# Retention/GLA pair thread: score matmuls and output matmuls of both heads issued together, with a wait for two free PSUM banks and one more work buffer

A Trainium2 kernel in Tile, reviewed for correctness before it was run.

## The reference

~~~python
import math
import jax, jax.numpy as jnp
from jax import lax
import numpy as np
D_MODEL = 2048
BATCH = 1
SEQ = 256
DEPTH = 2
DEC_BATCH = 8
DEC_SEQ = 4
PAST_LEN = 2048
PAGE_SIZE = 128
N_META = 16
CONV_K = 4
CHUNK = 64
MIX_W = D_MODEL
GROUP_W = MIX_W // 4
N_HEADS_GRP = 4
HEAD_V = GROUP_W // N_HEADS_GRP
DN_DK = HEAD_V
GLA_DK = HEAD_V // 2
RET_DK = HEAD_V // 2
GLA_RANK = 16
GLA_TAU = 16
LRU_BLOCKS = N_HEADS_GRP
LRU_C = 8
ROPE_BASE = 10000.0
EPS = 1e-6
DN_QKV_W = 3 * N_HEADS_GRP * DN_DK
IN_SIZES = (DN_QKV_W, N_HEADS_GRP, N_HEADS_GRP, GROUP_W,
            N_HEADS_GRP * GLA_DK, N_HEADS_GRP * GLA_DK, GROUP_W, GLA_RANK,
            N_HEADS_GRP * RET_DK, N_HEADS_GRP * RET_DK, GROUP_W, MIX_W)
IN_W = sum(IN_SIZES)
kernel_name = 'hymba_delta_lru_gla_retention_step'
def rms_norm(x, w=None):
    xf = x.astype(jnp.float32)
    y = xf * lax.rsqrt(jnp.mean(xf * xf, axis=-1, keepdims=True) + EPS)
    if w is not None:
        y = y * w.astype(jnp.float32)
    return y.astype(x.dtype)
def l2_normalize(x):
    return x * lax.rsqrt(jnp.sum(x * x, axis=-1, keepdims=True) + EPS)
def split_last(x, sizes):
    outs, off = [], 0
    for s in sizes:
        outs.append(x[..., off:off + s])
        off += s
    return outs
def causal_conv(x, buf, w):
    xp = jnp.concatenate([buf, x], axis=1)
    y = lax.conv_general_dilated(xp, w[:, None, :], window_strides=(1,), padding='VALID',
                                 dimension_numbers=('NWC', 'WIO', 'NWC'),
                                 feature_group_count=x.shape[-1])
    return y, xp[:, -(CONV_K - 1):]
def rotary(x, pos):
    half = x.shape[-1] // 2
    freqs = ROPE_BASE ** (-jnp.arange(half, dtype=jnp.float32) / half)
    ang = pos.astype(jnp.float32)[:, None] * freqs
    cos, sin = jnp.cos(ang)[None, :, None, :], jnp.sin(ang)[None, :, None, :]
    x1, x2 = x[..., :half], x[..., half:]
    return jnp.concatenate([x1 * cos - x2 * sin, x2 * cos + x1 * sin], axis=-1)
def to_chunks(x, c):
    b, l = x.shape[:2]
    return jnp.moveaxis(x.reshape(b, l // c, c, *x.shape[2:]), 1, 0)
def from_chunks(y):
    y = jnp.moveaxis(y, 0, 1)
    return y.reshape(y.shape[0], -1, *y.shape[3:])
def run_pieces(scan_fn, arrays, s0, pieces):
    outs, s = [], s0
    for start, stop, c in pieces:
        o, s = scan_fn(*[a[:, start:stop] for a in arrays], s, c)
        outs.append(o)
    return jnp.concatenate(outs, axis=1), s
def delta_chunk_scan(q, k, v, beta, g, s0, c):
    dv = v.shape[-1]
    incl = jnp.tril(jnp.ones((c, c), dtype=bool))
    strict = jnp.tril(jnp.ones((c, c), dtype=bool), -1)
    eye = jnp.eye(c, dtype=jnp.float32)
    def step(s, inp):
        qc, kc, vc, bc, gc = inp
        gcum = jnp.moveaxis(jnp.cumsum(gc, axis=1), 1, 2)
        decay = jnp.exp(jnp.where(incl, gcum[..., :, None] - gcum[..., None, :], -jnp.inf))
        kb = kc * bc[..., None]
        a = jnp.where(strict, jnp.einsum('bihk,bjhk->bhij', kb, kc) * decay, 0.0)
        rhs = jnp.concatenate([jnp.moveaxis(vc * bc[..., None], 1, 2),
                               jnp.moveaxis(kb, 1, 2) * jnp.exp(gcum)[..., None]], axis=-1)
        sol = lax.linalg.triangular_solve(a + eye, rhs, left_side=True, lower=True)
        u, w = sol[..., :dv], sol[..., dv:]
        v_new = u - jnp.einsum('bhik,bhkv->bhiv', w, s)
        attn = jnp.einsum('bihk,bjhk->bhij', qc, kc) * decay
        o = (jnp.einsum('bihk,bhi,bhkv->bihv', qc, jnp.exp(gcum), s)
             + jnp.einsum('bhij,bhjv->bihv', attn, v_new))
        g_last = gcum[..., -1]
        s_new = (s * jnp.exp(g_last)[..., None, None]
                 + jnp.einsum('bjhk,bhj,bhjv->bhkv', kc, jnp.exp(g_last[..., None] - gcum), v_new))
        return s_new, o
    s, o = lax.scan(step, s0, tuple(to_chunks(t, c) for t in (q, k, v, beta, g)))
    return from_chunks(o), s
def gla_chunk_scan(q, k, v, lg, s0, c):
    incl = jnp.tril(jnp.ones((c, c), dtype=bool))
    def step(s, inp):
        qc, kc, vc, lc = inp
        b = jnp.cumsum(lc, axis=1)
        rel = jnp.exp(jnp.where(incl[None, :, :, None, None], b[:, :, None] - b[:, None, :], -jnp.inf))
        attn = jnp.einsum('bihk,bjhk,bijhk->bhij', qc, kc, rel)
        o = (jnp.einsum('bihk,bhkv->bihv', qc * jnp.exp(b), s)
             + jnp.einsum('bhij,bjhv->bihv', attn, vc))
        b_last = b[:, -1]
        s_new = (s * jnp.exp(b_last)[..., None]
                 + jnp.einsum('bjhk,bjhv->bhkv', kc * jnp.exp(b_last[:, None] - b), vc))
        return s_new, o
    s, o = lax.scan(step, s0, tuple(to_chunks(t, c) for t in (q, k, v, lg)))
    return from_chunks(o), s
def retention_chunk_scan(q, k, v, s0, c, log_gamma):
    pos = jnp.arange(c, dtype=jnp.float32)
    rel = pos[:, None] - pos[None, :]
    intra = jnp.where(rel >= 0, jnp.exp(log_gamma[:, None, None] * jnp.maximum(rel, 0.0)), 0.0)
    from_state = jnp.exp(log_gamma[:, None] * (pos + 1.0))
    to_state = jnp.exp(log_gamma[:, None] * (c - 1.0 - pos))
    chunk_decay = jnp.exp(log_gamma * c)
    def step(s, inp):
        qc, kc, vc = inp
        attn = jnp.einsum('bihk,bjhk->bhij', qc, kc) * intra
        o = (jnp.einsum('bihk,hi,bhkv->bihv', qc, from_state, s)
             + jnp.einsum('bhij,bjhv->bihv', attn, vc))
        s_new = s * chunk_decay[:, None, None] + jnp.einsum('bjhk,hj,bjhv->bhkv', kc, to_state, vc)
        return s_new, o
    s, o = lax.scan(step, s0, tuple(to_chunks(t, c) for t in (q, k, v)))
    return from_chunks(o), s
def rg_lru(x, h0, wa, ba, wx, bx, lam):
    bsz, l, w = x.shape
    xb = x.reshape(bsz, l, LRU_BLOCKS, w // LRU_BLOCKS)
    r = jax.nn.sigmoid(jnp.einsum('blnc,ncd->blnd', xb, wa).reshape(bsz, l, w) + ba)
    i = jax.nn.sigmoid(jnp.einsum('blnc,ncd->blnd', xb, wx).reshape(bsz, l, w) + bx)
    log_a = -LRU_C * r * jax.nn.softplus(-lam)
    a = jnp.exp(log_a)
    b = jnp.sqrt(-jnp.expm1(2.0 * log_a)) * (i * x)
    b = b.at[:, 0].add(a[:, 0] * h0)
    def combine(left, right):
        return (left[0] * right[0], right[0] * left[1] + right[1])
    _, h = lax.associative_scan(combine, (a, b), axis=1)
    return h, h[:, -1]
def hybrid_layer(x, pos, pieces, s_delta, buf_delta, h_lru, buf_lru, s_gla, s_ret, lp):
    f32 = jnp.float32
    bsz, l, _ = x.shape
    nh = N_HEADS_GRP
    proj = jnp.einsum('bld,de->ble', rms_norm(x, lp['norm']), lp['w_in']).astype(f32)
    (qkv_a, alpha_a, beta_a, x_b, q_c, k_c, v_c, r_c, q_d, k_d, v_d, gate) = split_last(proj, IN_SIZES)
    qkv_a, new_buf_delta = causal_conv(qkv_a, buf_delta.astype(f32), lp['conv_a'].astype(f32))
    qkv_a = jax.nn.silu(qkv_a).reshape(bsz, l, 3, nh, DN_DK)
    q_a = l2_normalize(qkv_a[:, :, 0]) * (DN_DK ** -0.5)
    k_a = l2_normalize(qkv_a[:, :, 1])
    v_a = qkv_a[:, :, 2]
    beta = jax.nn.sigmoid(beta_a)
    g = -jnp.exp(lp['a_log'].astype(f32)) * jax.nn.softplus(alpha_a + lp['dt_bias'].astype(f32))
    o_a, new_s_delta = run_pieces(delta_chunk_scan, (q_a, k_a, v_a, beta, g), s_delta.astype(f32), pieces)
    o_a = rms_norm(o_a, lp['norm_a']).reshape(bsz, l, GROUP_W)
    x_b, new_buf_lru = causal_conv(x_b, buf_lru.astype(f32), lp['conv_b'].astype(f32))
    x_b = x_b + lp['conv_b_bias'].astype(f32)
    o_b, new_h_lru = rg_lru(x_b, h_lru.astype(f32), lp['lru_wa'].astype(f32), lp['lru_ba'].astype(f32),
                           lp['lru_wx'].astype(f32), lp['lru_bx'].astype(f32), lp['lru_lambda'].astype(f32))
    q_c = q_c.reshape(bsz, l, nh, GLA_DK) * (GLA_DK ** -0.5)
    k_c = k_c.reshape(bsz, l, nh, GLA_DK)
    v_c = v_c.reshape(bsz, l, nh, HEAD_V)
    lg_c = jax.nn.log_sigmoid(r_c @ lp['gla_w2'].astype(f32) + lp['gla_b2'].astype(f32))
    lg_c = lg_c.reshape(bsz, l, nh, GLA_DK) / GLA_TAU
    o_c, new_s_gla = run_pieces(gla_chunk_scan, (q_c, k_c, v_c, lg_c), s_gla.astype(f32), pieces)
    o_c = rms_norm(o_c, lp['norm_c']).reshape(bsz, l, GROUP_W)
    q_d = rotary(q_d.reshape(bsz, l, nh, RET_DK), pos)
    k_d = rotary(k_d.reshape(bsz, l, nh, RET_DK), pos) * (RET_DK ** -0.5)
    v_d = v_d.reshape(bsz, l, nh, HEAD_V)
    log_gamma = jnp.log(1.0 - 2.0 ** (-5.0 - jnp.arange(nh, dtype=f32)))
    ret_fn = lambda q, k, v, s, c: retention_chunk_scan(q, k, v, s, c, log_gamma)
    o_d, new_s_ret = run_pieces(ret_fn, (q_d, k_d, v_d), s_ret.astype(f32), pieces)
    o_d = rms_norm(o_d).reshape(bsz, l, GROUP_W)
    mixed = jnp.concatenate([o_a, o_b, o_c, o_d], axis=-1) * jax.nn.silu(gate)
    y = x + jnp.einsum('ble,ed->bld', mixed.astype(x.dtype), lp['w_out'])
    return y, (new_s_delta, new_buf_delta, new_h_lru, new_buf_lru, new_s_gla, new_s_ret)
def setup_inputs(seed: int = 0) -> dict:
    key = jax.random.key(seed)
    ks = jax.random.split(key, 32)
    f32 = jnp.float32
    nh = N_HEADS_GRP
    bw = GROUP_W // LRU_BLOCKS
    def nrm(k, shape, s):
        return s * jax.random.normal(k, shape, f32)
    a_log = jnp.log(jax.random.uniform(ks[10], (DEPTH, nh), f32, 1.0, 16.0))
    dt = jnp.exp(jax.random.uniform(ks[11], (DEPTH, nh), f32, math.log(1e-3), math.log(0.1)))
    dt_bias = dt + jnp.log(-jnp.expm1(-dt))
    a0 = jax.random.uniform(ks[12], (DEPTH, GROUP_W), f32, 0.9, 0.999) ** (1.0 / LRU_C)
    lru_lambda = jnp.log(a0) - jnp.log1p(-a0)
    return {
        'x_prompt': nrm(ks[0], (BATCH, SEQ, D_MODEL), 1.0),
        'x_sample': nrm(ks[1], (DEC_BATCH, DEC_SEQ, D_MODEL), 1.0),
        'state_delta': nrm(ks[2], (DEPTH, DEC_BATCH, nh, DN_DK, HEAD_V), 0.1),
        'state_delta_conv': nrm(ks[3], (DEPTH, DEC_BATCH, CONV_K - 1, DN_QKV_W), 1.0),
        'state_lru': nrm(ks[4], (DEPTH, DEC_BATCH, GROUP_W), 0.5),
        'state_lru_conv': nrm(ks[5], (DEPTH, DEC_BATCH, CONV_K - 1, GROUP_W), 1.0),
        'state_gla': nrm(ks[6], (DEPTH, DEC_BATCH, nh, GLA_DK, HEAD_V), 0.5),
        'state_ret': nrm(ks[7], (DEPTH, DEC_BATCH, nh, RET_DK, HEAD_V), 0.5),
        'meta_tokens': nrm(ks[8], (N_META, D_MODEL), 1.0),
        'norm_w': 1.0 + nrm(ks[9], (DEPTH, D_MODEL), 0.01),
        'w_in': nrm(ks[13], (DEPTH, D_MODEL, IN_W), D_MODEL ** -0.5),
        'conv_a': nrm(ks[14], (DEPTH, CONV_K, DN_QKV_W), CONV_K ** -0.5),
        'a_log': a_log,
        'dt_bias': dt_bias,
        'norm_a': 1.0 + nrm(ks[15], (DEPTH, HEAD_V), 0.01),
        'conv_b': nrm(ks[16], (DEPTH, CONV_K, GROUP_W), CONV_K ** -0.5),
        'conv_b_bias': nrm(ks[17], (DEPTH, GROUP_W), 0.01),
        'lru_wa': nrm(ks[18], (DEPTH, LRU_BLOCKS, bw, bw), bw ** -0.5),
        'lru_ba': nrm(ks[19], (DEPTH, GROUP_W), 0.01),
        'lru_wx': nrm(ks[20], (DEPTH, LRU_BLOCKS, bw, bw), bw ** -0.5),
        'lru_bx': nrm(ks[21], (DEPTH, GROUP_W), 0.01),
        'lru_lambda': lru_lambda,
        'gla_w2': nrm(ks[22], (DEPTH, GLA_RANK, nh * GLA_DK), GLA_RANK ** -0.5),
        'gla_b2': nrm(ks[23], (DEPTH, nh * GLA_DK), 0.01),
        'norm_c': 1.0 + nrm(ks[24], (DEPTH, HEAD_V), 0.01),
        'w_out': nrm(ks[25], (DEPTH, MIX_W, D_MODEL), 0.5 * MIX_W ** -0.5),
        'final_norm': 1.0 + nrm(ks[26], (D_MODEL,), 0.01),
    }
def reference(x_prompt, x_sample, state_delta, state_delta_conv, state_lru, state_lru_conv, state_gla,
              state_ret, meta_tokens, norm_w, w_in, conv_a, a_log, dt_bias, norm_a, conv_b, conv_b_bias,
              lru_wa, lru_ba, lru_wx, lru_bx, lru_lambda, gla_w2, gla_b2, norm_c, w_out, final_norm):
    f32 = jnp.float32
    nh = N_HEADS_GRP
    bp, lp_len = x_prompt.shape[0], x_prompt.shape[1]
    ls = x_sample.shape[1]
    meta = jnp.broadcast_to(meta_tokens[None].astype(x_prompt.dtype), (bp, N_META, D_MODEL))
    hp = jnp.concatenate([meta, x_prompt], axis=1)
    hs = x_sample
    pos_p = jnp.arange(N_META + lp_len)
    pos_s = PAST_LEN + jnp.arange(ls)
    pieces_p = ((0, N_META, N_META), (N_META, N_META + lp_len, math.gcd(lp_len, CHUNK)))
    pieces_s = ((0, ls, math.gcd(ls, CHUNK)),)
    p_states, s_states = [], []
    for layer in range(DEPTH):
        lp = {'norm': norm_w[layer], 'w_in': w_in[layer], 'conv_a': conv_a[layer], 'a_log': a_log[layer],
              'dt_bias': dt_bias[layer], 'norm_a': norm_a[layer], 'conv_b': conv_b[layer],
              'conv_b_bias': conv_b_bias[layer], 'lru_wa': lru_wa[layer], 'lru_ba': lru_ba[layer],
              'lru_wx': lru_wx[layer], 'lru_bx': lru_bx[layer], 'lru_lambda': lru_lambda[layer],
              'gla_w2': gla_w2[layer], 'gla_b2': gla_b2[layer], 'norm_c': norm_c[layer], 'w_out': w_out[layer]}
        hp, st_p = hybrid_layer(
            hp, pos_p, pieces_p,
            jnp.zeros((bp, nh, DN_DK, HEAD_V), f32), jnp.zeros((bp, CONV_K - 1, DN_QKV_W), f32),
            jnp.zeros((bp, GROUP_W), f32), jnp.zeros((bp, CONV_K - 1, GROUP_W), f32),
            jnp.zeros((bp, nh, GLA_DK, HEAD_V), f32), jnp.zeros((bp, nh, RET_DK, HEAD_V), f32), lp)
        hs, st_s = hybrid_layer(
            hs, pos_s, pieces_s, state_delta[layer], state_delta_conv[layer], state_lru[layer],
            state_lru_conv[layer], state_gla[layer], state_ret[layer], lp)
        p_states.append(st_p)
        s_states.append(st_s)
    p_delta, p_delta_conv, p_lru, p_lru_conv, p_gla, p_ret = [
        jnp.stack([st[i] for st in p_states]) for i in range(6)]
    s_delta, s_delta_conv, s_lru, s_lru_conv, s_gla, s_ret = [
        jnp.stack([st[i] for st in s_states]) for i in range(6)]
    y_prompt = rms_norm(hp, final_norm)[:, N_META:]
    y_sample = rms_norm(hs, final_norm)
    return (y_prompt, y_sample, p_delta, p_delta_conv, p_lru, p_lru_conv, p_gla, p_ret,
            s_delta, s_delta_conv, s_lru, s_lru_conv, s_gla, s_ret)
_drawn_inputs = setup_inputs
def setup_inputs(seed=0):
    import zlib
    import numpy as np
    out = dict(_drawn_inputs(seed))
    spreads = {}
    factors = {'norm_w': 3.353,
     'norm_a': 26.902,
     'lru_ba': 37.971,
     'lru_bx': 24.512,
     'gla_b2': 8.0,
     'norm_c': 30.2,
     'final_norm': 33.612,
     'conv_b_bias': 3.678}
    for name, (base, spread) in spreads.items():
        noise = np.random.default_rng([zlib.crc32(name.encode()), seed]).standard_normal(out[name].shape)
        drawn = base * np.exp(spread * noise) if base else spread * noise
        out[name] = __import__('jax').numpy.asarray(drawn.astype(out[name].dtype))
    for name, factor in factors.items():
        out[name] = (out[name] * factor).astype(out[name].dtype)
    return out
~~~

## The kernel before

This version passed the check below.

Parts that the change does not touch are left out, as marked.

~~~python
import math
from contextlib import ExitStack
import numpy as np
import concourse.bass as bass
import concourse.tile as tile
from concourse import mybir
from concourse._compat import with_exitstack
F32 = mybir.dt.float32
F32R = mybir.dt.float32r
U8 = mybir.dt.uint8
AF = mybir.ActivationFunctionType
ALU = mybir.AluOpType
PSUM = bass.MemoryType.PSUM
DRAM = bass.MemoryType.DRAM
L = 2
T = 304
TP = 272
KT = 16
NM = 16
NIN = 49
CH = [(0, 128), (128, 128), (256, 48)]
LEVELS = [64, 32, 16, 8, 4, 2, 1]
LN = {64: 256, 32: 256, 16: 256, 8: 272, 4: 272, 2: 304, 1: 304}
MLEV = [16, 8, 4, 2, 1]
# ... lines 25 to 38 left out
KU = 4
HB = 4
RB = 4
NH = KT // KU
NW = 16
NN = 20
NS9 = 5
KEEP = 5
LATE = 19
RETIRE = 32
HOLD = 24
BACKLOG = 2
QUEUE = 3
MARGIN = 0.2
SLACK = 0.4
SLICED = ("levm", "cst", "par", "bufs", "cvo", "o", "xs")
BIG = ("xh", "xl", "xf")
FT = 4
PARTS = (slice(0, 1), slice(1, KU))
WARM = 10
LAG = 4
SMALL = 5
SERIAL = True
FREE = 1
LOADK = 2
POLL = 1
CSTU = 9
SPARE = 6
GATES = [4, 5, 6, 7, 0, 1, 8, 9, 10, 11, 12, 13, 14, 15, 2, 3]
ORDER = tile_order()
# ... lines 69 to 73 left out
PC = {}
# ... lines 75 to 81 left out
NPAR = _n + 16
CC = {}
# ... lines 84 to 87 left out
NCST = _n
# ... lines 89 to 97 left out
def constants():
# ... lines 99 to 106 left out
    D = np.zeros((128, 4, T), f)
    FS = np.zeros((128, 2, T), f)
    TS = np.zeros((128, 3, 4), f)
    rm = np.ones((128, T), f)
    for ci, (c0, n) in enumerate(CH):
        for j in range(n):
            sj, pj = seq_of(ci, j)
# ... lines 114 to 119 left out
            for i in range(j, n):
# ... lines 121 to 124 left out
                for h in range(4):
                    D[j, h, c0 + i] = f(0.125) * np.exp(f(lg[h] * f(pi - pj)))
                for k, s in enumerate(MLEV):
                    if pi // (2 * s) == pj // (2 * s) and pj % (2 * s) < s <= pi % (2 * s):
                        lev[j, k, 32 * ci + i % 64 // (2 * s) * s + i % s] = 1
# ... lines 130 to 135 left out
    put("m8", m8)
    so, st = np.zeros((128, 96), f), np.zeros((128, 128), f)
    for j in range(48):
        for u in range(2):
            so[slot(u, j), 48 * u + j] = 1
        st[j, slot(0, j)] = 1
    put("so", so)
    sm = np.zeros((128, 96), f)
    for g in range(4):
# ... lines 145 to 149 left out
    pos = np.concatenate([np.arange(TP), np.tile(2048 + np.arange(4), 8)]).astype(f)
# ... lines 151 to 156 left out
    for h in range(4):
        for k, n in enumerate((128, 16, 4)):
            dec[64 * (h % 2):64 * (h % 2) + 64, h // 2, k] = np.exp(f(lg[h] * f(n)))
    put("dec", dec.reshape(128, -1))
# ... lines 161 to 177 left out
class Clocks:
    def __init__(self):
        self.t = dict.fromkeys("PAVGSD", 0.0)
        self.wrote, self.read, self.slot = {}, {}, {}
        self.turn = {}
        self.ready = 0.0
        self.last = ""
# ... lines 185 to 187 left out
    def key(self, ap):
        n = ap.tensor.name
        n = self.slot.get(n, n)
        if n.split("_")[0] in BIG:
            return n, ap.offset % (KT * T) // T
        return (n, ap.offset) if n.split("_")[0] in SLICED else n
    def seen(self, table, k, kind="-"):
        end, by = table.get(k, (0.0, kind))
        return end if by == kind else end + 0.1
    def free(self, ap):
        k = self.key(ap)
        return max(self.seen(self.wrote, k), self.seen(self.read, k))
    def settled(self, ap):
        return self.seen(self.wrote, self.key(ap)) + SLACK <= self.pe
    def op(self, kind, cost, outs, ins):
        outs, ins = [self.key(x) for x in outs], [self.key(x) for x in ins]
        own = kind if kind not in "SG" else ""
        start = max([self.t[kind]] + [self.seen(self.wrote, k, own) for k in ins] +
                    [self.seen(self.wrote, k, kind) for k in outs if kind != "S" or self.wrote.get(k, "  ")[1] != "S"] +
                    [self.seen(self.read, k, own) for k in outs])
        if kind == "P" and cost < 0.2 and outs[0][:4] == "main" and self.last != "main":
            cost += 0.06
        if kind == "P":
            self.last = outs[0][:4]
        if kind == "S":
            self.t["S"] = start + 0.48
            self.t["D"] = max(self.t["D"], start + 1.13) + cost
            end = self.t["D"] + 0.9
        else:
            self.t[kind] = end = start + cost
        for k in ins:
            if self.read.get(k, (0.0, ""))[0] < end:
                self.read[k] = end, kind
        for k in outs:
            self.wrote[k] = end, kind
        self.ready = max(self.ready, end + MARGIN)
def size(ap):
    n = 1
# ... lines 226 to 228 left out
def price(kind, name, n, ap, cols):
    if kind == "P":
        rate = 0.0009 if name == "transpose" else 0.00167 if cols is None else 0.000425
        return max(0.05, n * rate) * (0.3 if ap.shape[0] == 32 else 1)
    if kind == "A":
        return 0.1 + 0.00083 * n + 0.08 * cols
    if kind == "V":
        return 0.08 + 0.00104 * n + 0.05 * cols
    if kind == "S":
        return max(0.05, ap.shape[0] * n * 4 / 3.6e5) * (2 if ap.shape[-1] == 32 else 1)
    if name == "memset":
        return 0.04 + 0.0009 * n
# ... lines 241 to 245 left out
class Engine:
    def __init__(self, real, kind, clocks):
        self.real, self.kind, self.clocks = real, kind, clocks
    def __getattr__(self, name):
        f = getattr(self.real, name)
        def call(*a, **k):
            r = f(*a, **k)
            aps = [x for x in a if hasattr(x, "tensor")]
            out = k["out"] if "out" in k else aps.pop(0)
            ins = aps + [v for q, v in k.items() if q != "out" and hasattr(v, "tensor")]
            cols = None if self.kind == "P" else sum(size(x) == 1 for x in ins)
            if self.kind == "P" and ins[0].dtype == F32R:
                cols = 1
            self.clocks.op(self.kind, price(self.kind, name, size(out), out, cols), [out], ins)
            return r
        return call
class Threads:
    def __init__(self, clocks):
        self.live, self.clocks = [], clocks
    def add(self, g, first=False, tag=None):
        t = [g, self.clocks.ready, tag]
        self.live.insert(0, t) if first else self.live.append(t)
    def poll(self, slack=BACKLOG):
        c = self.clocks
        for t in list(self.live):
            if t[1] > c.pe or max(c.t["A"], c.t["V"]) > c.pe + slack or not self.banks(t[2]):
                continue
            c.ready = 0.0
            try:
                next(t[0])
                t[1] = c.ready
            except StopIteration:
                self.live.remove(t)
    def banks(self, tag):
        c = self.clocks
        return tag is None or all(max(c.seen(c.wrote, k), c.seen(c.read, k)) <= c.pe for k in
                                  (f"{tag}{(c.turn.get(tag, -1) + 1 + i) % 3}" for i in range(FREE)))
    def idle(self):
        self.clocks.t["P"] += 0.2
        self.poll()
@with_exitstack
def trunk(ctx: ExitStack, tc: tile.TileContext, I, O):
    nc = tc.nc
    clk = Clocks()
    pe, act, dve, pool, sp = (Engine(e, k, clk) for e, k in ((nc.tensor, "P"), (nc.scalar, "A"), (nc.vector, "V"),
                                                             (nc.gpsimd, "G"), (nc.sync, "S")))
    mul, add, sub = ALU.mult, ALU.add, ALU.subtract
    table = [None]
    SETS = {AF.Exp: ("natural_log_exp_and_others",), AF.Ln: ("natural_log_exp_and_others",),
            AF.Silu: ("silu_and_others",), AF.Sigmoid: ("sigmoid_and_others",),
            AF.Tanh: ("sigmoid_and_others", "silu_and_others")}
    def tables(func):
        want = SETS.get(func)
        if want and table[0] not in want:
            nc.scalar.preload_act_table_set(want[0])
            clk.t["A"] += 1.3
            table[0] = want[0]
    def activ(out, in_, func, **kw):
        tables(func)
        act.activation(out, in_, func, **kw)
    def store(out, in_):
        r = clk.ready
        sp.dma_start(out=out, in_=in_)
        clk.ready = r
    def put(out, in_):
        r = clk.ready
        while clk.t["S"] > clk.pe + QUEUE:
            clk.ready = 0.0
            yield
        clk.ready = max(clk.ready, r)
        store(out, in_)
    def settled(*bs):
        while not all(clk.settled(b) for b in bs):
            yield
    one = ctx.enter_context(tc.tile_pool(name="one", bufs=1))
    wp = ctx.enter_context(tc.tile_pool(name="wp", bufs=3))
    two = ctx.enter_context(tc.tile_pool(name="two", bufs=2))
    pm = ctx.enter_context(tc.tile_pool(name="pm", bufs=2, space=PSUM))
    pb = ctx.enter_context(tc.tile_pool(name="pb", bufs=3, space=PSUM))
    dr = ctx.enter_context(tc.tile_pool(name="dr", bufs=1, space=DRAM))
    ctx.enter_context(tc.manual_schedule())
    cst = one.tile([128, NCST], F32, name="cst")
    par = one.tile([128, NPAR], F32, name="par")
    levm = one.tile([128, len(MLEV), 88], U8, name="levm")
    ones = one.tile([128, 128], F32, name="ones")
    onesr = one.tile([128, 128], F32R, name="onesr")
    eps = one.tile([128, 4], F32, name="eps")
    def C(name, a=0, n=1):
        return cst[:, CC[name] + a:CC[name] + a + n]
    def PA(name, l, a=0, n=1):
        k = PC[name, l] if (name, l) in PC else PC[name]
        return par[:, k + a:k + a + n]
    ident = C("id", 0, 128)
    xh = one.tile([128, KT, T], F32R, name="xh", tag="xh")
    xl = one.tile([128, KT, T], F32R, name="xl")
    rstd = one.tile([128, T], F32, name="rstd")
    ssq = one.tile([128, T], F32, name="ssq")
    bufs = one.tile([128, 16, 24], F32, name="bufs")
    cvo = one.tile([128, 16, 27], F32, name="cvo")
    lst = one.tile([128, L, 4, 8], F32, name="lst")
    lso = one.tile([128, 4, 9], F32, name="lso")
    col = one.tile([128, 4, 3, 4], F32, name="col")
    coef = one.tile([128, 1], F32, name="coef")
    nlam = one.tile([128, 8], F32, name="nlam")
    glP = {}
    zk = [one.tile([128, 320], F32, name=f"zk{i}") for i in range(2)]
    zq = [one.tile([128, 2, 152], F32, name=f"zq{i}") for i in range(2)]
    lx = {k: one.tile([128, 288], F32, name=f"lx{k}") for k in "dgr"}
    tails = {k: one.tile([16, 128], F32, name=f"ktb{k}") for k in "gr"}
    els = one.tile([128, 12], F32, name="els")
    diag = one.tile([128, 6], F32, name="diag")
    o_dram = dr.tile([128, KT, T], F32, name="o_dram")
    xs_dram = dr.tile([128, KT, T], F32, name="xs_dram")
    scr_rows = [dr.tile([8, T], F32, name=f"rows{l}") for l in range(L)]
    tags = {}
    def fixed(tag, shape, dtype=F32):
        t = one.tile(shape, dtype, name=tag, tag=tag)
# ... lines 363 to 379 left out
    def lend(old):
        spare.clear()
        lent.clear()
        for i in range(2 * KT):
            b = place(i, F32)
            lent[b.tensor.name] = i // 2
            spare.append([max([clk.pe] + [clk.free(t) for t in old]), b])
    def ripe(q):
        return [x for x in q if x[0] <= clk.pe]
    def choose(wide):
# ... lines 390 to 393 left out
        n = ripe(narrows)
        if m and (at["e"] < LATE or not n):
            return spare, sorted(m, key=lambda x: -lent[x[1].tensor.name])
        return (narrows, n) if n else (wides, w if len(w) > (KEEP if waits[0] < 20 else 0) else [])
    def take(n=1, wide=False):
        r = []
        while len(r) < n:
            q, c = choose(wide)
            if c:
# ... lines 403 to 407 left out
    waits = [0]
    def take_now(wide=False):
        waits[0] = 0
        for _ in range(600):
# ... lines 412 to 415 left out
            waits[0] += 1
            bg.idle()
        raise RuntimeError("no buffer")
    def give(*bs):
# ... lines 420 to 422 left out
    def claim(kt):
        i = GATES.index(kt)
        bs = [x for x in ripe(spare) if lent[x[1].tensor.name] == i]
        if len(bs) < 2:
            return False
        for x in bs:
            spare.remove(x)
        mh[kt], ml[kt] = place(2 * i, F32R), place(2 * i + 1, F32R)
        return True
    def take9():
        while not ripe(S9s):
            yield
        x = min(ripe(S9s), key=lambda x: x[0])
        S9s.remove(x)
        return x[1]
    def give9(*bs):
        S9s.extend([clk.free(b), b] for b in bs)
    turn = clk.turn
    def spin(t, tag, n):
        turn[tag] = (turn.get(tag, -1) + 1) % n
        clk.slot[t.tensor.name] = f"{tag}{turn[tag]}"
        return t
    def pt(tag):
        return spin(pb.tile([128, 512], F32, tag=tag, name=tag), tag, 3)
    def pmain():
        return spin(pm.tile([128, 512], F32, tag="main", name="main"), "main", 2)
# ... lines 449 to 454 left out
    def load(u, to=KU):
# ... lines 456 to 458 left out
        if u == 0:
            if u not in raws:
                raws[u] = spin(wp.tile([128, KU, 128], F32, tag="raw", name="raw", bufs=RB), "raw", RB)
# ... lines 462 to 464 left out
        raws[u] = spin(wp.tile([128, KU, 128], F32, tag="raw", name="raw", bufs=RB), "raw", RB)
        store(raws[u], (I["w_in"][l, e - 1] if ph == "in" else I["w_out"][l, e])[:, KU * q:KU * q + KU, :])
    def split(u):
# ... lines 468 to 470 left out
        his[u] = spin(wp.tile([128, KU, 128], F32R, tag="hi", name="hi", bufs=HB), "hi", HB)
        los[u] = spin(wp.tile([128, KU, 128], F32R, tag="lo", name="lo", bufs=HB), "lo", HB)
# ... lines 473 to 488 left out
    def x_split(l, kt, x):
        nw = PA("nw", l, kt)
        activ(xh[:, kt, :], x, AF.Copy, scale=nw)
        dve.scalar_tensor_tensor(xl[:, kt, :], x, nw, xh[:, kt, :].bitcast(F32), op0=mul, op1=sub)
    def squares(kt, x, sq=None, last=False):
        a = ssq[:, T - x.shape[-1]:]
        if kt == 0:
# ... lines 496 to 541 left out
    def evac_conv(l, i, ps, c0):
# ... lines 543 to 545 left out
        ct = spin(two.tile([128, 332], F32, tag="ct", name="ct", bufs=3), "ct", 3)
# ... lines 547 to 555 left out
    def conv_taps(l, i, ct, out):
        yield
        sv = seqs(ct)
        acc = spin(two.tile([128, 332], F32, tag="acc", name="acc"), "acc", 2)
# ... lines 560 to 582 left out
    def rows_thread(l):
# ... lines 584 to 593 left out
        R = slice(0, 64)
# ... lines 595 to 716 left out
    def totals(tag, sq):
# ... lines 718 to 720 left out
        hi, lo = (spin(two.tile([128, T], F32R, tag=k, name=k, bufs=1), k, 1) for k in ("hq", "lq"))
# ... lines 722 to 729 left out
        return ps
    def o_norm(tag, l, kt, ot, sq, wcol, scale, bias, lnscale):
        ps = yield from totals(tag, sq[:, :T])
        activ(sq[:, :T], ps[:, :T], AF.Ln, scale=scale, bias=bias)
# ... lines 734 to 741 left out
    LNC = math.log(128.0 ** -0.5)
    def delta_thread(l, p, tag):
        hs = (2 * p, 2 * p + 1)
        yield from need(("rows", l))
        dk = dr.tile([20, 1024], F32, tag="dk", name="dk", bufs=4)
        dx = dr.tile([20, 1024], F32, tag="dx", name="dx", bufs=4)
        K, Q, V, KN, VB, KTL, Eb, AT, qe, egl = ({} for _ in range(10))
        yield from need(*[("conv", l, k + h) for h in hs for k in (0, 4, 8)])
        GB = yield from take(2)
        BB = yield from take(2, True)
# ... lines 752 to 759 left out
        KN = dict(enumerate((yield from take(2, True))))
# ... lines 761 to 779 left out
        for h in range(2):
# ... lines 781 to 792 left out
            egl[h] = one.tile([128, 11], F32, tag=f"egl{p}{h}", name="egl")
# ... lines 794 to 805 left out
        BM = BB
# ... lines 807 to 849 left out
        XB = yield from take(1, True)
# ... lines 851 to 860 left out
        UF = dict(enumerate((yield from take(2, True))))
        MS = yield from take(1, True)
# ... lines 863 to 957 left out
        LQ, SL, R = {}, {}, {}
# ... lines 959 to 968 left out
        for h in range(2):
# ... lines 970 to 977 left out
            spots(lx["d"], 0, slice(0, 128), KN[h])
            spots(lx["d"], 1, slice(0, 128), qe[h])
            give(KN[h])
            yield
# ... lines 982 to 985 left out
        for h in range(2):
            ps = pt(tag)
            pe.matmul(ps[:, :128], uf[h][0:48, 2, :], ch(VB[h], 2, 48), start=True, stop=False)
            pe.matmul(ps[:, :128], SL[h][:, 128:256], SL[h][:, 0:128], start=False, stop=True)
            activ(ch(VN[h], 2, 48), ps[:48, :128], AF.Copy)
            hi_lo(R[h][:, 128:256], ps[:, :128], 96)
            give(UF[h], VB[h])
            yield
        for h in range(2):
            lq, sel = LQ[h], SL[h]
            advance(tag, S9[h], 0, 1, [(slice(0, 128), lq[0:16, 0:128], ch(VN[h], 2, 16))])
            give(KTL[h])
            yield
            ps = pt(tag)
            pe.matmul(ps[:, 0:128], ch(VN[h], 0), AT[h][:, 0:128], start=True, stop=True)
            pe.matmul(ps[:, 128:256], SS[h][:, 0:128], qe[h][:, 128:256], start=True, stop=False)
            pe.matmul(ps[:, 128:256], ch(VN[h], 1), AT[h][:, 128:256], start=False, stop=True)
            pe.matmul(ps[:, 256:304], sel[:, 0:128], C("so", 48, 48), start=True, stop=False)
            pe.matmul(ps[:, 256:304], ch(VN[h], 2, 48), AT[h][0:48, 256:304], start=False, stop=True)
            activ(sel[:, :T], ps[:, :T], AF.Copy)
            activ(lq[:, :T], ps[:, :T], AF.Square, scale=math.sqrt(1e6 / 16384.0))
            give(SS[h], AT[h], qe[h], VN[h])
            yield
            pool.tensor_add(lq[:, :T], lq[:, :T], Q[h][:, :T])
            give(Q[h])
            yield
            yield from o_norm(tag, l, hs[h], sel, lq, PA("na", l), 1e-6, eps[:, 1:2], eps[:, 2:3])
            give(lq)
        for h in range(2):
# ... lines 1015 to 1017 left out
            for b in (0, 4):
                advance(tag, S9[h], 1 + b, 4, [(slice(0, 128), R[h][:, 0:128], vm[:, b:b + 4, :])])
            give(recast(R[h], F32))
            give9(recast(vm, F32))
# ... lines 1022 to 1026 left out
    def lru_thread(l, tag):
# ... lines 1028 to 1031 left out
        x = [got.pop(("conv", l, 12 + n)) for n in range(4)]
        activ(nlam[:, 0:4], PA("lam", l, 0, 4), AF.Abs)
        activ(nlam[:, 0:4], nlam[:, 0:4], AF.Exp, scale=-1.0)
        activ(nlam[:, 0:4], nlam[:, 0:4], AF.Ln, bias=1.0)
        activ(nlam[:, 4:8], PA("lam", l, 0, 4), AF.Relu, scale=-1.0)
        yield
        dve.tensor_add(nlam[:, 0:4], nlam[:, 0:4], nlam[:, 4:8])
# ... lines 1039 to 1042 left out
        for n in range(4):
            r[n], i[n] = yield from take(2)
            ps1, ps2 = pt(tag), pt(tag)
            pe.matmul(ps1[:, :T], wlru[:, n, 0], x[n][:, :T], start=True, stop=True)
            pe.matmul(ps2[:, :T], wlru[:, n, 1], x[n][:, :T], start=True, stop=True)
            activ(r[n][:, :T], ps1[:, :T], AF.Sigmoid, bias=PA("lba", l, n))
            activ(i[n][:, :T], ps2[:, :T], AF.Sigmoid, bias=PA("lbx", l, n))
            if n:
                pool.tensor_mul(x[n - 1][:, :T], x[n - 1][:, :T], i[n - 1][:, :T])
# ... lines 1052 to 1063 left out
        for n in range(4):
            t[n] = yield from take()
            activ(t[n][:, :T], r[n][:, :T], AF.Square)
            if n % 2:
                yield
# ... lines 1069 to 1072 left out
        for n in range(4):
            activ(i[n][:, :T], i[n][:, :T], AF.Ln, bias=eps[:, 3:4])
            activ(i[n][:, :T], i[n][:, :T], AF.Exp, scale=0.5)
            pool.tensor_mul(t[n][:, 0:8], r[n][:, TP:T:4], lst[:, l, n, :])
# ... lines 1077 to 1095 left out
    def pair_thread(l, p, m, tag):
# ... lines 1097 to 1100 left out
        if m == "r":
            tab = yield from take(2)
            tb = yield from take9()
            tq = tb.rearrange("p a b -> p (a b)")
            yield from put(tq[:, :3 * T], I["ret"][p][:, :3 * T])
            for h in range(2):
                yield from put(tab[h][:, :T], I["ret"][p][:, (3 + h) * T:(4 + h) * T])
            cos, sin, fs = (tq[:, k * T:k * T + T] for k in range(3))
        yield from need((m + "k", l, p))
# ... lines 1110 to 1117 left out
        Q, K = got.pop((m + "q", l, p)), got.pop((m + "k", l, p))
        V = [got.pop((m + "v", l, 2 * p + h)) for h in range(2)]
        S9 = yield from take9()
        yield from put(S9[:, 1:9, :], I["s_gla" if m == "g" else "s_ret"][l, p])
        qe = yield from take()
        kt = (yield from take()) if m == "g" else None
        AT = yield from take(2)
        VT = yield from take(2, True)
        if m == "g":
            P_ = glP[p][:, :T]
            activ(qe[:, :T], P_, AF.Exp, scale=-1.0 / 16)
            dve.tensor_scalar(els[:, 0:2], P_[:, 127:256:128], -1.0 / 16, None, op0=mul)
            dve.tensor_scalar(els[:, 2:11], P_[:, 271:304:4], -1.0 / 16, None, op0=mul)
            dve.tensor_sub(fours(kt), fours(P_), fours(P_)[:, :, 3:4].to_broadcast([128, 8, 4]))
            pool.memset(K[:, T:384], 0.0)
            yield
            for k, (c0, n) in enumerate(((0, 128), (128, 128), (256, 16))):
                activ(kt[:, c0:c0 + n], P_[:, c0:c0 + n], AF.Exp, scale=1.0 / 16, bias=els[:, k:k + 1])
            activ(kt[:, TP:T], kt[:, TP:T], AF.Exp, scale=1.0 / 16)
            pool.tensor_mul(qe[:, :T], qe[:, :T], Q[:, :T])
            E = yield from take()
            pool.tensor_mul(E[:, :T], K[:, :T], Q[:, :T])
            yield
            activ(els[:, 0:11], els[:, 0:11], AF.Exp)
        else:
            yield from settled(tb, *tab)
            for t, s in zip((Q, K), sw):
                pool.tensor_mul(t[:, :T], t[:, :T], cos)
                dve.tensor_mul(s[:, :T], s[:, :T], sin)
            yield
            for t, s in zip((Q, K), sw):
                dve.tensor_add(t[:, :T], t[:, :T], s[:, :T])
            pool.memset(K[:, T:384], 0.0)
            give(*sw)
            yield
            pool.tensor_mul(qe[:, :T], Q[:, :T], fs)
        for h in range(2):
            pool.memset(VT[h][:, 256:384], 0.0)
        yield
        if m == "g":
            ps2 = pt(tag)
            for c, (c0, n) in enumerate(CH):
                pe.matmul(ps2[:n, 2 * c:2 * c + 2], E[:, c0:c0 + n], C("hs", 0, 2), start=True, stop=True)
            activ(diag[:, 0:4], ps2[:, 0:4], AF.Copy)
            activ(diag[0:48, 4:6], ps2[0:48, 4:6], AF.Copy)
            give(E)
        for h in range(2):
            r = slice(64 * h, 64 * h + 64)
            ps = pt(tag)
            ps2 = pt(tag) if m == "r" else None
            for c, (c0, n) in enumerate(CH):
                pe.transpose(ps[:n, 128 * c:128 * c + 128], V[h][:, c0:c0 + n], ident)
                if m == "r":
                    pe.matmul(ps2[:, c0:c0 + n], K[r, 128 * c:128 * c + 128], Q[r, c0:c0 + n], start=True, stop=True)
            activ(VT[h][:, 0:256], ps[:, 0:256], AF.Copy)
            activ(VT[h][:48, 256:384], ps[:48, 256:384], AF.Copy)
            if m == "g":
                for c, (c0, n) in enumerate(CH):
                    activ(AT[h][:, c0:c0 + n], ident[:, 0:n], AF.Copy, scale=diag[:, 2 * c + h:2 * c + h + 1])
            else:
                dve.tensor_mul(AT[h][:, :T], ps2[:, :T], tab[h][:, :T])
            copies(V[0][:, 64 * h:], V[h], 4)
            yield
        if m == "r":
            give(*tab)
            give9(tb)
        else:
            D = yield from take()
            E = yield from take()
            stage = {}
            def prep(k, part):
                s = LEVELS[k]
                n = LN[s]
                nb = n // (2 * s)
                d = (D, E)[k % 2]
                vw = lambda t: t[:, :n].rearrange("p (b u s) -> p b u s", u=2, s=s)
                if part == 0:
                    ref = vw(P_)[:, :, 0, s - 1:s].to_broadcast([128, nb, s])
                    dve.tensor_sub(vw(d)[:, :, 0, :], vw(P_)[:, :, 0, :], ref)
                    dve.tensor_sub(vw(d)[:, :, 1, :], ref, vw(P_)[:, :, 1, :])
                elif part == 1:
                    activ(d[:, :n], d[:, :n], AF.Exp, scale=1.0 / 16)
                else:
                    pool.tensor_mul(vw(zk[k % 2])[:, :, 0, :], vw(d)[:, :, 0, :], vw(K)[:, :, 0, :])
                    for h in range(2):
                        r = slice(64 * h, 64 * h + 64)
                        dve.tensor_mul(zq[k % 2][r, h, :n // 2].rearrange("p (b s) -> p b s", s=s),
                                       vw(d)[r, :, 1, :], vw(Q)[r, :, 1, :])
            def gram(k):
                s = LEVELS[k]
                n = LN[s]
                Z, Y = zk[k % 2], zq[k % 2]
                ps = pt(tag)
                late = lambda h, a, w: ps[:, 152 * h + a:152 * h + a + w]
                for c0 in range(0, n, 128):
                    for b in (0,) if s == 64 or c0 == 256 else (0, 64):
                        a, w = c0 // 2 + b // 2, min(max(32, s), (n - c0) // 2)
                        o = ps[b:b + 64, 0:304].rearrange("p (h a) -> p h a", h=2)[:, :, a:a + w]
                        pe.matmul(o, Z[:, c0 + b:c0 + b + 64], Y[:, :, a:a + w], start=True, stop=True)
                if s >= 32:
                    for a in range(0, 128, 2 * s):
                        v = lambda t, x: t[a:a + s].rearrange("p (c i) -> p c i", c=2)[:, :, x:x + s]
                        for h in range(2):
                            activ(v(AT[h][:, 0:256], a + s), v(late(h, 0, 128), a // 2), AF.Copy)
                    return
                lev = lambda t, c: t.rearrange("p (c k s) -> p c k s", c=c, s=s)
                for h in range(2):
                    for b in (0, 64):
                        r = slice(b, b + 64)
                        o = AT[h][r, 0:256].rearrange("p (c k u s) -> p c k u s", c=2, u=2, s=s)
                        o = o[:, :, b // (2 * s):(b + 64) // (2 * s), 1, :]
                        x = late(h, 0, 128)[r].rearrange("p (c x) -> p c x", c=2)[:, :, b // 2:b // 2 + 32]
                        dve.copy_predicated(o, lev(levm[r, MLEV.index(s), 0:64], 2),
                                            x.rearrange("p c (k s) -> p c k s", s=s))
                    if n > 256:
                        r, w = slice(0, 64), (n - 256) // 2
                        o = AT[h][r, 256:n].rearrange("p (k u s) -> p k u s", u=2, s=s)[:, :, 1, :]
                        dve.copy_predicated(o, lev(levm[r, MLEV.index(s), 64:64 + w], 1)[:, 0],
                                            lev(late(h, 128, w)[r], 1)[:, 0])
# ... lines 1237 to 1248 left out
        KTL = yield from take()
        R = yield from take(2)
        R = [recast(x, F32R) for x in R]
        ps, ps2 = pt(tag), pt(tag)
        for c in range(2):
            pe.transpose(ps[:, 128 * c:128 * c + 128], K[:, 128 * c:128 * c + 128], ident)
        pe.transpose(ps[0:16, 256:384], K[:, 256:TP], ident)
        for b in range(2):
            for h in range(2):
                pe.transpose(ps2[:, 256 * h + 128 * b:256 * h + 128 * b + 128], V[h][:, 128 * b:128 * b + 128], ident)
        if m == "g":
            activ(KTL[:, 0:256], ps[:, 0:256], AF.Copy)
# ... lines 1261 to 1269 left out
        for b in range(2):
            hm = C("hs", 0, 2)[:, :, None].to_broadcast([128, 2, 64])
            v, k = ps2[:, 128 * b:128 * b + 128], ps2[:, 256 + 128 * b:384 + 128 * b]
            sc = C("T4", p) if m == "r" else None
            if sc is None:
# ... lines 1275 to 1277 left out
            for h in range(2):
                r, own = slice(64 * h + 32, 64 * h + 64), slice(64 * h, 64 * h + 64)
                if sc is None:
                    dve.tensor_sub(R[b][r, own], k[r, own], R[b][r, own].bitcast(F32))
                else:
                    dve.scalar_tensor_tensor(R[b][r, own], k[r, own], sc[r], R[b][r, own].bitcast(F32),
                                             op0=mul, op1=sub)
            activ(R[b][:, 128:256], v, AF.Copy)
            dve.scalar_tensor_tensor(R[b][:, 128:256], R[b][:, 128:256].bitcast(F32), C("um", 0), v,
                                     op0=mul, op1=add)
        for h in range(2):
            spots(lx[m], h, slice(64 * h, 64 * h + 64), qe)
        give(*V, K, Q)
        if m == "g":
            give(kt)
        SS = yield from take()
        yield
        ps = pt(tag)
        for c in range(2):
            for h in range(2):
                b = 128 * c + 64 * h
                pe.matmul(ps[64 * h:64 * h + 64, 128 * c:128 * c + 128], KTL[:, b:b + 64],
                          VT[h][:, 128 * c:128 * c + 128], start=True, stop=True)
        activ(SS[:, 0:128], ps[:, 0:128], AF.Copy)
        yield
        d1 = els[:, 1:2] if m == "g" else C("dec", 3 * p)
        dve.scalar_tensor_tensor(S9[:, 0, :], SS[:, 0:128], d1, ps[:, 128:256], op0=mul, op1=add)
        give(KTL)
        yield
        sel = yield from take()
        yield from settled(S9)
        pr = reads(tag, lx[m], S9)
        activ(sel[:, 0:128], pr, AF.Copy)
        if m == "g":
            pool.tensor_mul(S9, S9, els[:, 2:11, None].to_broadcast([128, 9, 128]))
        else:
            pool.tensor_scalar(S9[:, 0, :], S9[:, 0, :], C("dec", 3 * p + 1), None, op0=mul)
            pool.tensor_scalar(S9[:, 1:9, :], S9[:, 1:9, :], C("dec", 3 * p + 2), None, op0=mul)
        yield
        sq = yield from take()
        for h in range(2):
            r = slice(64 * h, 64 * h + 64)
            rs = slice(64 * h, 64 * h + 48)
            ps = pt(tag)
            pe.matmul(ps[:, 0:128], VT[h][:, 0:128], AT[h][:, 0:128], start=True, stop=True)
            pe.matmul(ps[:, 128:256], SS[r, 0:128], qe[r, 128:256], start=True, stop=False)
            pe.matmul(ps[:, 128:256], VT[h][:, 128:256], AT[h][:, 128:256], start=False, stop=True)
            pe.matmul(ps[:, 256:304], sel[:, 0:128], C("so", 48 * h, 48), start=True, stop=False)
            pe.matmul(ps[:, 256:304], VT[h][:, 256:384], AT[h][:, 256:304], start=False, stop=True)
            o = AT[h]
            activ(o[:, :T], ps[:, :T], AF.Copy)
            activ(sq[:, :T], ps[:, :T], AF.Square)
            yield
            kt_ = (8 if m == "g" else 12) + 2 * p + h
            yield from o_norm(tag, l, kt_, o, sq, PA("nc", l) if m == "g" else None, 1.0 / 128, eps[:, 0:1], 0.0)
        give(sq, sel, SS, qe)
        advance(tag, S9, 0, 1, [(slice(64 * h, 64 * h + 64), ktb[:, 64 * h:64 * h + 64], VT[h][0:16, 256:384])
                                for h in range(2)])
        give(*VT)
        vm = recast((yield from take9()), F32R)
        for b in range(2):
            spread(vm[:, 4 * b:4 * b + 4], R[b], C("m4", 0, 4))
        yield
        for b in range(2):
            advance(tag, S9, 1 + 4 * b, 4, [(slice(0, 128), R[b][:, 0:128], vm[:, 4 * b:4 * b + 4, :])])
            yield
        give9(recast(vm, F32))
        give(*[recast(x, F32) for x in R])
        nm = "gla" if m == "g" else "ret"
        yield from settled(S9)
        yield from put(O["p_" + nm][l, p], S9[:, 0, :])
        yield from put(O["s_" + nm][l, p], S9[:, 1:9, :])
        give9(S9)
    def skip(l):
        return NM if l == L - 1 else 0
    def gate_thread(l):
        c0 = skip(l)
        for k0 in range(0, KT, 2):
            ks = GATES[k0:k0 + 2]
            for kt in ks:
                while at["e"] < RETIRE or not claim(kt):
                    yield
            os_ = {}
            for kt in ks:
                yield from need(("o", l, kt))
                os_[kt] = got.pop(("o", l, kt))
                if os_[kt] is None:
                    os_[kt] = yield from take()
                    yield from settled(o_dram[:, kt, :])
# ... lines 1367 to 1391 left out
    def mixers(l):
# ... lines 1393 to 1403 left out
        def deltas():
            for p in range(2):
                yield from delta_thread(l, p, "d")
        bg.add(gate_thread(l))
        bg.add(deltas(), tag="d")
        bg.add(chain(), tag="e")
        if not SERIAL:
            bg.add(lru_thread(l, "e"), tag="e")
        bg.add(rets(), tag="e")
    nc.scalar.preload_act_table_set("silu_and_others")
    table[0] = "silu_and_others"
# ... lines 1415 to 1425 left out
    load_x(KU, 2 * KU)
    for t, v in ((ones, 1.0), (eps[:, 0:1], 1e-6), (eps[:, 1:2], 1e-12),
                 (eps[:, 2:3], LNC), (eps[:, 3:4], 1e-37), (col, 0.0),
                 (lx["d"], 0.0), (lx["g"], 0.0), (lx["r"], 0.0), (diag, 0.0), (zk[0], 0.0), (zk[1], 0.0), (zq[0], 0.0), (zq[1], 0.0)):
        pool.memset(t, v)
# ... lines 1431 to 1443 left out
    def begin(u):
# ... lines 1445 to 1460 left out
        if kt == KT:
            small_scale(0)
            bg.add(level_masks())
    def first_small():
        for k in range(KT):
# ... lines 1466 to 1479 left out
    def evac_out(l, e, ps, xf):
# ... lines 1481 to 1483 left out
        if l == 0:
# ... lines 1485 to 1491 left out
            if e > SMALL + 2:
                while len(held) > 1:
                    release()
        else:
            ys.append(squares(e, xr, last=e == KT - 1))
            dve.tensor_scalar(xf[:, e, :], xr, PA("fn", 0, e), None, op0=mul)
            give(xb)
    for u, (l, ph, e, q) in enumerate(units):
# ... lines 1500 to 1512 left out
        if ph == "out" and q == 0:
# ... lines 1514 to 1516 left out
            if e == 0 and l == L - 1:
                xf = one.tile([128, KT, T], F32, name="xf", tag="xh").rearrange("p k t -> p (k t)")
# ... lines 1519 to 1576 left out
OUTS = {"y": (128, KT, T - NM), "p_delta": (L, 4, 128, 128), "s_delta": (L, 4, 128, 8, 128),
# ... lines 1578 to 1642 left out
def kernel(**inputs):
# ... lines 1644 to 1648 left out
    I = {k: nc.dram_tensor(f"in_{k}_dram", v.shape, mybir.dt.from_np(v.dtype), kind="ExternalInput").ap()
         for k, v in packed.items()}
    O = {k: nc.dram_tensor(f"out_{k}_dram", s, F32, kind="ExternalOutput").ap() for k, s in OUTS.items()}
# ... lines 1652 to 1656 left out
~~~

## The change

The change makes the two heads of a retention or GLA pair run their 64-row matmuls back to back, so that the halves on rows 0-63 and 64-127 of the PE array can overlap. Each head gets its own PSUM bank. A new generator, `vacant`, holds the thread until the timing model says the next two banks of its tag are idle, so the PE does not stall on them. The output stage evacuates both heads first, each into its own square buffer, and then normalises them one after the other.

~~~diff
--- before.py
+++ after.py
@@ -279,8 +279,13 @@
     def banks(self, tag):
         c = self.clocks
         return tag is None or all(max(c.seen(c.wrote, k), c.seen(c.read, k)) <= c.pe for k in
                                   (f"{tag}{(c.turn.get(tag, -1) + 1 + i) % 3}" for i in range(FREE)))
+    def vacant(self, tag, n):
+        c = self.clocks
+        while not all(max(c.seen(c.wrote, k), c.seen(c.read, k)) <= c.pe for k in
+                      (f"{tag}{(c.turn.get(tag, -1) + 1 + i) % 3}" for i in range(n))):
+            yield
     def idle(self):
         self.clocks.t["P"] += 0.2
         self.poll()
 @with_exitstack
@@ -1160,23 +1165,28 @@
                 pe.matmul(ps2[:n, 2 * c:2 * c + 2], E[:, c0:c0 + n], C("hs", 0, 2), start=True, stop=True)
             activ(diag[:, 0:4], ps2[:, 0:4], AF.Copy)
             activ(diag[0:48, 4:6], ps2[0:48, 4:6], AF.Copy)
             give(E)
-        for h in range(2):
-            r = slice(64 * h, 64 * h + 64)
+        if m == "r":
+            yield from bg.vacant(tag, 2)
+            ps2 = [pt(tag), pt(tag)]
+            for c, (c0, n) in enumerate(CH):
+                for h in range(2):
+                    r = slice(64 * h, 64 * h + 64)
+                    pe.matmul(ps2[h][:, c0:c0 + n], K[r, 128 * c:128 * c + 128], Q[r, c0:c0 + n],
+                              start=True, stop=True)
+            for h in range(2):
+                dve.tensor_mul(AT[h][:, :T], ps2[h][:, :T], tab[h][:, :T])
+            yield
+        for h in range(2):
             ps = pt(tag)
-            ps2 = pt(tag) if m == "r" else None
             for c, (c0, n) in enumerate(CH):
                 pe.transpose(ps[:n, 128 * c:128 * c + 128], V[h][:, c0:c0 + n], ident)
-                if m == "r":
-                    pe.matmul(ps2[:, c0:c0 + n], K[r, 128 * c:128 * c + 128], Q[r, c0:c0 + n], start=True, stop=True)
             activ(VT[h][:, 0:256], ps[:, 0:256], AF.Copy)
             activ(VT[h][:48, 256:384], ps[:48, 256:384], AF.Copy)
             if m == "g":
                 for c, (c0, n) in enumerate(CH):
                     activ(AT[h][:, c0:c0 + n], ident[:, 0:n], AF.Copy, scale=diag[:, 2 * c + h:2 * c + h + 1])
-            else:
-                dve.tensor_mul(AT[h][:, :T], ps2[:, :T], tab[h][:, :T])
             copies(V[0][:, 64 * h:], V[h], 4)
             yield
         if m == "r":
             give(*tab)
@@ -1313,25 +1323,28 @@
         else:
             pool.tensor_scalar(S9[:, 0, :], S9[:, 0, :], C("dec", 3 * p + 1), None, op0=mul)
             pool.tensor_scalar(S9[:, 1:9, :], S9[:, 1:9, :], C("dec", 3 * p + 2), None, op0=mul)
         yield
-        sq = yield from take()
+        sqs_ = yield from take(2)
+        yield from bg.vacant(tag, 2)
+        ps = [pt(tag), pt(tag)]
         for h in range(2):
             r = slice(64 * h, 64 * h + 64)
-            rs = slice(64 * h, 64 * h + 48)
-            ps = pt(tag)
-            pe.matmul(ps[:, 0:128], VT[h][:, 0:128], AT[h][:, 0:128], start=True, stop=True)
-            pe.matmul(ps[:, 128:256], SS[r, 0:128], qe[r, 128:256], start=True, stop=False)
-            pe.matmul(ps[:, 128:256], VT[h][:, 128:256], AT[h][:, 128:256], start=False, stop=True)
-            pe.matmul(ps[:, 256:304], sel[:, 0:128], C("so", 48 * h, 48), start=True, stop=False)
-            pe.matmul(ps[:, 256:304], VT[h][:, 256:384], AT[h][:, 256:304], start=False, stop=True)
-            o = AT[h]
-            activ(o[:, :T], ps[:, :T], AF.Copy)
-            activ(sq[:, :T], ps[:, :T], AF.Square)
-            yield
+            pe.matmul(ps[h][:, 128:256], SS[r, 0:128], qe[r, 128:256], start=True, stop=False)
+        for h in range(2):
+            pe.matmul(ps[h][:, 128:256], VT[h][:, 128:256], AT[h][:, 128:256], start=False, stop=True)
+            pe.matmul(ps[h][:, 0:128], VT[h][:, 0:128], AT[h][:, 0:128], start=True, stop=True)
+            pe.matmul(ps[h][:, 256:304], sel[:, 0:128], C("so", 48 * h, 48), start=True, stop=False)
+            pe.matmul(ps[h][:, 256:304], VT[h][:, 256:384], AT[h][:, 256:304], start=False, stop=True)
+            activ(AT[h][:, :T], ps[h][:, :T], AF.Copy)
+            activ(sqs_[h][:, :T], ps[h][:, :T], AF.Square)
+        yield
+        for h in range(2):
             kt_ = (8 if m == "g" else 12) + 2 * p + h
-            yield from o_norm(tag, l, kt_, o, sq, PA("nc", l) if m == "g" else None, 1.0 / 128, eps[:, 0:1], 0.0)
-        give(sq, sel, SS, qe)
+            yield from o_norm(tag, l, kt_, AT[h], sqs_[h], PA("nc", l) if m == "g" else None, 1.0 / 128, eps[:, 0:1],
+                              0.0)
+            give(sqs_[h])
+        give(sel, SS, qe)
         advance(tag, S9, 0, 1, [(slice(64 * h, 64 * h + 64), ktb[:, 64 * h:64 * h + 64], VT[h][0:16, 256:384])
                                 for h in range(2)])
         give(*VT)
         vm = recast((yield from take9()), F32R)
~~~

## The check

The check is the build for the chip, then a run in the instruction-level simulator with its race detector on. The run must end, and the outputs must be finite and agree with the reference within bounds. The ways it can end:

A. it passes
B. a data race: two accesses to the same memory (SBUF, PSUM or DRAM) that nothing orders, a PSUM bank conflict among them
C. a semaphore race: a wait that different increments can meet, or an increment or clear that is not ordered with a wait and can change what the wait sees
D. deadlock or hang: instructions wait on each other for ever, whether the build finds the cycle, the simulator stops, or the run times out
E. NaN or inf turns up in an output or on the way
F. wrong values: finite, but they differ from the reference by more than the check allows
G. a read of memory that was never written or still holds another tile's data, or an access out of bounds
H. the build refuses the kernel: no space, an operand or instruction that the hardware rules do not allow, or a check of the builder such as low-precision accumulation
I. the chip stops the program with an error

## The review, before the run

**PSUM accumulation in the output stage.** This is the riskiest edit, because the column ranges of each bank are now written in another order. For head `h`:
- `SS[r]`×`qe[r]` goes to columns 128:256 with `start=True`.
- `VT`×`AT` goes to the same columns with `start=False, stop=True`.
- Only then does columns 0:128 start with `start=True`, followed by the 256:304 pair.

The Trainium skill's PSUM page says a starting matmul clears the written bits of the whole bank over its quadrants and leaves the data. When 0:128 starts, the 128:256 group is already closed, so only finished bits are lost. Between head 0's opening matmul and its accumulation there is only head 1's opening matmul, in another bank. The terms and their order are unchanged, so the sums are too.

**Row tiles.** The same page warns that two row tiles may not write one bank at once. In the score loop, rows 0-63 always write `ps2[0]` and rows 64-127 always write `ps2[1]`. The two `SS` matmuls likewise write `ps[0]` and `ps[1]`. The full-height matmul that follows a 64-row one in the same bank existed before. Safe.

**Coverage of the scores.** `CH` gives 128+128+48 = 304 columns, so `ps2[h][:, :T]` is fully written before `tensor_mul`. `K[:, T:384]` is zeroed earlier, so reading `K[r, 256:384]` is defined. `settled(tb, *tab)` and the dependency tracking cover `tab`. `AT[h]` is written over all `:T` before any reader.

**Slots of the PSUM tag.** `pb` has three slots per tag, and "e" is shared by `chain()` and `rets()`. Both new pairs are allocated, filled and fully read before the next `yield`, so this thread holds two tiles only inside one step. The other "e" thread can hold one across a yield: the state matmul's `ps`, read after `yield` by the `S9[:, 0, :]` update. That makes 1 + 2 = 3, which fits. The old score loop and the `ps, ps2 = pt(tag), pt(tag)` step also took two in one step. The output stage is new in taking two. If hidden code keeps two tiles over a yield, the count would reach four and the build could deadlock. No visible line does so.

**`vacant` itself.** It checks the next two rotation indices from `turn`, and `pt` takes exactly those with no yield between. It yields without emitting an instruction; if reached at once after a resume, `c.ready` is 0.0 and the thread is polled again soon. The main loop or `idle` advances `c.pe`, and the recorded bank times are finite. No PSUM tile is held while it waits, so it cannot block the other thread's release. `bg` and `c.pe` already exist.

**Work buffers.** `take(2)` replaces one `take()`, one extra buffer per pair. By then `V` (two), `K`, `Q`, `KTL` and, for GLA, `kt` have been given back. `SS`, `sel` and two squares come to four buffers, so the thread's own peak does not rise. The remaining risk is hold-and-wait among the delta, chain, retention and gate threads, ending in "no buffer" or an endless wait. Narrow takes may fall back on wide buffers beyond `KEEP`, which softens it.

**Buffer lifetimes.** `sqs_[h]` is given only after its own `o_norm`. `AT[h]` passes to `o_norm` as before. `sel`, `SS` and `qe` are given after both heads. The buffers are persistent tiles, so reuse is ordered by tracked accesses.

**Names.** `rs`, `o` and the old `sq` have no later visible use in the thread. `r` is dropped from a loop that no longer needs it. `ps2` as a list is rebound before its next use as a tile.

**Tables.** Copy and Square are outside `SETS`. The Ln/Exp calls in `o_norm` still go through `tables` in emission order.

**Least trusted place:** the global interleaving. A shifted schedule changes which threads hold "e" slots and work buffers together, and part of `totals`, `chain` and `take` is not visible.

Chances: A 0.86, B 0.01, C 0.01, D 0.05, E 0.01, F 0.02, G 0.01, H 0.03, I 0.00

Forecast: A

## The result

The version passed the check. It also gave the right result on a Trainium2 chip.

## Which parts matter

Each of these was run through the same check:

- the change without its part at lines 1164 to 1171 (from `for h in range(2):`) of the kernel before: read memory that it had not written, or went out of bounds ("RuntimeError: Attempt to read data for sbuf tensor n10_3659 (id: 530) accessed memory that's potentially conflicting with /   - n10_3083 (line 367, id: 476)")
- the change without its part at lines 1317 to 1333 (from `sq = yield from take()`) of the kernel before: passed the check

## Why

**Scores: one writer for `AT`.** For retention, the only printed write to `AT` before the output stage is `dve.tensor_mul(AT[h][:, :T], ps2[h][:, :T], tab[h][:, :T])`. It covers all 304 columns, because `CH` is 128 + 128 + 48. It stands before the first printed reader, the output matmul on `AT[h][:, 128:256]`. The `K` tail that the third score matmul uses is cleared earlier by `pool.memset(K[:, T:384], 0.0)`.

The run without lines 1164 to 1171 bears on this. That span ends before the old `else:` and its `dve.tensor_mul`, which stand at 1177 and 1178. If their deletion stayed in, the old loop still fills `ps2` but nothing multiplies it into `AT`. The output matmuls would then read bytes that belong to the buffer's previous handle, and the tool refused exactly such a read: n10_3659 against n10_3083. The link from n10_3659 to `AT` is inferred. If line 367 is counted in the version that was run, where `vacant` adds five lines above it, it is line 362 of the kernel before, `t = one.tile(shape, dtype, name=tag, tag=tag)` in `fixed`, which makes a handle for a tag and does not say which variable held it. On that reading this run shows that removal and replacement must go together. It does not show that the old score order fails beside the new output stage.

**Output: accumulation in one bank.** Head `h` opens columns 128:256 with `start=True` and closes them with `start=False, stop=True`. Only after that does `ps[h][:, 0:128]` start. The Trainium skill's PSUM page says a starting matmul clears the written bits of the whole bank on its quadrants and leaves the data. Finished columns therefore survive. On the chip, moving the 0:128 matmul between the two 128:256 matmuls would make the second overwrite, and the `SS`×`qe` term would be lost (not run).

**Heads in separate banks.** The 64-row matmuls alternate between rows 0-63 and 64-127, but `ps2[0]` and `ps[0]` belong to head 0 and `ps2[1]` and `ps[1]` to head 1. In these two stages no two open groups share a bank. On the chip, one shared bank would let head 1's start clear head 0's bits before its accumulating matmul (not run).

**Two square buffers.** Both heads are now evacuated before either is normalised. With the old single `sq`, head 1's `AF.Square` would overwrite head 0's squares before its `o_norm`, and head 0 would get the wrong scale (not run). `sqs_ = yield from take(2)` prevents it, and `give(sqs_[h])` comes after that head's `o_norm`.

**PSUM slots.** There are three per tag. Each pair is allocated, filled and read with no `yield` between, so a pair is held only inside one step. The build and the run ended, so slots and work buffers suffice in this schedule. A `yield` between the allocation and the evacuation could let another thread of the same tag ask for a slot while both are held (not run).

**`vacant`.** It emits no instruction. Correctness rests on tracked dependencies and slot releases; `vacant` chooses when the thread resumes, and with that the order in which the threads' instructions are issued.

**What the runs decide.** The full change passes, and so does the new score stage with the old output stage. No run shows the new output stage alone with a complete old score stage. No timing is shown, so the benefit of the pairing is not settled.

## On a chip

If the two row tiles overlap on the PE array, they must not write the same PSUM bank and quadrant; the Trainium skill's PSUM page says that raises a collision or gives silently wrong sums. In both changed stages the code keeps each head's 64-row matmuls in its own bank, and the run on the chip gave the right result.

## The review in hindsight

The forecast was right. Two steps decided it: that the 128:256 group "is already closed" when 0:128 starts, and the slot count "1 + 2 = 3, which fits". The sentence "`AT[h]` is written over all `:T` before any reader" named the property that the failing partial run most likely breaks, though the review did not say that the moved `tensor_mul` is its only printed retention writer before the output stage.

There is one real flaw. The premise of "The buffers are persistent tiles, so reuse is ordered by tracked accesses" was asserted without support; no run contradicts the ordering itself. The message sets n10_3659 against n10_3083, two handles that conflict over the same memory. The printed `place(i, F32)`, `place(2 * i, F32R)` and `recast(x, F32R)` already suggested new handles over old bytes. With fresh handles, a buffer that has been taken must be written before it is read, so the argument needs the write coverage of each taken buffer and cannot rest on persistence. The review had checked that coverage for `AT`, so the conclusion stood.

## What to carry to other kernels

When a computation moves out of a shared loop, check that the old write's removal and the new write arrive together, and that the buffer is fully written before its first reader; a recycled buffer can be refused by the simulator if read under a handle that never wrote it. When matmuls of several groups are reordered, check bank by bank, and within a bank quadrant by quadrant, that no starting matmul falls between another group's start and its last accumulation. Keep row tiles that may run at once in separate banks.
